# A change to a kernel

A Trainium2 kernel in raw Bass. Each change is traced through the code before it is run; then its result is given, and at the end why.

## The inputs

From the reference program:

~~~python
D_MODEL = 1024
BATCH = 1
SEQ = 512
DEPTH = 1
CTX_LEN = 256
GRID_W = 64
NORM_EPS = 1e-6
A_GROUPS = 8
A_WIDTH = 1024
A_GW = A_WIDTH // A_GROUPS
A_CHUNK = 128
B_HEADS = 8
B_HEAD_DIM = 128
B_WIDTH = B_HEADS * B_HEAD_DIM
B_CHUNK = 64
SHORT_CONV = 3
D_FF = 2816
FFN_CONV = 3
OFF_K = 0
OFF_V = OFF_K + B_WIDTH
OFF_BA = OFF_V + B_WIDTH
OFF_Q = OFF_BA + 4 * B_HEADS
OFF_Z = OFF_Q + B_WIDTH
OFF_U = OFF_Z + B_WIDTH
OFF_AV = OFF_U + A_WIDTH
OFF_GA = OFF_AV + A_WIDTH
OFF_GB = OFF_GA + D_MODEL
IN_COLS = OFF_GB + D_MODEL
STATE_COLS = OFF_Q
_first_inputs = first_inputs
_narrow_inputs = first_inputs
DEPTH_2 = 2
HEAD_DIM = 64
NA_HEADS = 8
NA_WIDTH = NA_HEADS * HEAD_DIM
WIN_R = 8
WIN_C = 16
GQA_Q_HEADS = 8
GQA_KV_HEADS = 2
GQA_GROUP = GQA_Q_HEADS // GQA_KV_HEADS
GQA_WIDTH = GQA_Q_HEADS * HEAD_DIM
GQA_KV_WIDTH = GQA_KV_HEADS * HEAD_DIM
Q_BLOCK = 128
ROPE_THETA = 10000.0
ROT_AXIS = HEAD_DIM // 2
EPS = 1e-6
KV_COLS = 2 * NA_WIDTH + 2 * GQA_KV_WIDTH
def setup_inputs(seed=0):
    out = dict(first_inputs(seed))
    for name, value in second_inputs(seed + 1).items():
        if name != "x":
            out[name + "_2"] = value
    return out
def setup_inputs(seed=0):
    import zlib
    import numpy as np
    out = dict(_drawn_inputs(seed))
    spreads = {}
    factors = {'ctx_2': 8.0,
     'b_ada_2': 8.0,
     'norm_g_2': 8.0,
     'q_norm_a_2': 8.0,
     'k_norm_a_2': 8.0,
     'q_norm_b_2': 8.0,
     'k_norm_b_2': 8.0,
     'rpb_2': 8.0}
    for name, (base, spread) in spreads.items():
        noise = np.random.default_rng([zlib.crc32(name.encode()), seed]).standard_normal(out[name].shape)
        drawn = base * np.exp(spread * noise) if base else spread * noise
        out[name] = jnp.asarray(drawn.astype(out[name].dtype))
    for name, factor in factors.items():
        out[name] = (out[name] * factor).astype(out[name].dtype)
    return out
~~~

## The kernel

This version passes the check below. Parts that the changes do not touch are left out, as marked.

~~~python
from contextlib import ExitStack
import concourse.bass as bass
import numpy as np
from concourse import mybir
F32 = mybir.dt.float32
ACT = mybir.ActivationFunctionType
ALU = mybir.AluOpType
AX_X = mybir.AxisListType.X
P = 128
D = 1024
KT = D // P
SEQ, CTX = 512, 256
# ... lines 13 to 15 left out
HEADS = 8
# ... lines 17 to 33 left out
FREE = 1
# ... lines 35 to 43 left out
T_VA = T_HEAD + 4 * HEADS
T_U = T_VA + 8
T_MERGE = T_U + 8
T_OUT = T_MERGE + 32
T_UP = T_OUT + 8
T_DOWN = T_UP + 2 * FT
T_B2 = T_DOWN + 24
L_VA, L_QK, L_BQK, L_VB, L_Z, L_MERGE, L_OUT, L_ALL = 0, 4, 12, 17, 18, 26, 50, 58
# ... lines 52 to 58 stand in the diff
N_Z, N_MERGE, N_OUT2, N_LAYER = 0, 4, 20, 29
QK_PAIRS, QK_FIRST = (6, 4), (0, 4)
def pair_at(l, stage):
    return N_MIX + N_UP + N_DOWN + N_LAYER * l + QK_PAIRS[l] + stage
def qk_at(l, p):
    return pair_at(l, p - QK_PAIRS[l])
def down_at(p, c):
    return N_MIX + N_UP + 3 * p + c
MOD_RING = 4
# ... lines 68 to 88 left out
def build(nc, a_stream, a_vecs, a_ident, a_con1, a_con2, a_x, a_ctx, a_ctx2, a_wba, a_lnrows, a_ws, a_bs, a_bias,
          a_mods, a_conds, a_out):
    ctx = ExitStack()
    with ctx:
        arena = ctx.enter_context(nc.sbuf_tensor("arena", [P, 53000], F32))
        psum = ctx.enter_context(nc.psum_tensor("psum", [P, 8, 512], F32))
        gc_rows = nc.dram_tensor("gc_rows", (2 * HEADS, TOK), F32).ap()
        sems = {}
        def s(name):
            if name not in sems:
                sems[name] = ctx.enter_context(nc.semaphore(name))
            return sems[name]
# ... lines 101 to 120 left out
        ones = keep.take(P)
        ring = keep.take(RING, SLOT)
        X = keep.take(KT, TOK)
        H = keep.take(KT, TOK)
# ... lines 125 to 134 left out
        OB = b1.take(HEADS, SEQ)
        U = b1.take(8, SEQ)
# ... lines 137 to 164 left out
        S = hp.take(2, 6, P)
# ... lines 166 to 171 left out
        first_sq = arena[:, S_AT:S_AT + 2 * TOK].rearrange("p (a b) -> p a b", a=2)
        pre_rows = flat2(ktok)[:, 0:SEQ]
        ba_rows = flat2(vtok)
# ... lines 175 to 180 stand in the diff
        vst = mp.take(5, XC)
        vsq = mp.take(D)
# ... lines 183 to 188 stand in the diff
        xp = Region(xp_at, 53000)
        mring = xp.take(MOD_RING, D)
# ... lines 191 to 197 left out
        HT = fp.take(4, 4, HALF)
        WS = fp.take(4, 4 * P)
# ... lines 200 to 208 left out
        OBm = [v.rearrange("p (k c) -> p k c", k=4)
               for v in (*(joins[:, D * n:D * n + D] for n in range(3)), lnrows[:, 0, :])]
        plain_sum = xp.take(SEQ)
        thirds = [*(arena[:, cf_at + n * 3 * HALF:cf_at + (n + 1) * 3 * HALF] for n in range(2)),
                  joins[:, 8 * HALF:11 * HALF], rest]
        GT = [[HT[:, n] for n in range(4)],
              [H[:, 4 * j:4 * j + 4, HALF * c:HALF * c + HALF] for j in range(2) for c in range(2)],
              [thirds[n].rearrange("p (k c) -> p k c", k=3) for n in (0, 1, 2, 3)]]
        plain_root = sqb[:, 0, 0:SEQ]
# ... lines 218 to 236 left out
        WS2 = late.take(4, 4 * P)
# ... lines 238 to 241 left out
        MG2 = arena[:, MG2_AT:MG2_AT + KT * TOK].rearrange("p (a b) -> p a b", a=KT)
# ... lines 243 to 311 left out
        def down_rows(c):
            return G[:, 8 * c:8 * c + 2 * DOWN_K[c]]
        def sums_of(v, kt, w):
            return [v[:, n * kt * w:(n + 1) * kt * w].rearrange("p (k c) -> p k c", k=kt) for n in range(4)]
        def quarters(v, kt, w):
            return [[v[:, kt * j:kt * j + kt, w * c:w * c + w] for c in range(2)] for j in range(2)]
# ... lines 318 to 330 left out
        def weights(pe, t, i=None, per=0):
            if i is None:
                pe.wait_ge(s(f"ring{t % RING}"), 16 * (t // RING + 1))
            else:
                pe.wait_ge(s(f"ring{t % RING}"), 16 * (t // RING + 1) + (16 * per // RING) * i)
            return ring[:, t % RING, :]
        @block.tensor
        def _(pe):
            def mm(out, lhsT, rhs, start=True, stop=True):
                return pe.matmul(out, lhsT, rhs, start=start, stop=stop, skip_group_check=True)
            def product(t, rhs, bank, ctx_bank=None, i=None, per=0, kt=KT, k0=0, first=True, last=True,
                        ready=None):
                w = weights(pe, t, i, per)
                for k in range(kt):
                    if ready is not None:
                        pe.wait_ge(s(ready[0]), ready[1] + k + 1)
                    wk = w[:, k * P:(k + 1) * P]
                    m = mm(psum[:, bank, 0:SEQ], wk, rhs[:, k0 + k, 0:SEQ], first and k == 0, last and k == kt - 1)
                    if ctx_bank is not None:
                        m = mm(psum[:, ctx_bank, 0:CTX], wk, rhs[:, k0 + k, SEQ:TOK], k == 0, k == kt - 1)
                m.then_inc(s("used"), 1)
# ... lines 352 to 378 left out
            def seven_products(n, banks, w1, w2, sums, kt, b, bt, input_sums, before=None, ready=None, second=None):
                x, y, z = banks
                a11, a12 = w1[:, 0:kt * P], w1[:, kt * P:2 * kt * P]
                part(x, a11, b[0][0], kt, True, False, ready).then_inc(s("seven"), 1)
                if before is not None:
                    before()
                    pe.wait_ge(s("join"), 3 * n - 1)
                pe.wait_ge(s(input_sums[0]), input_sums[1])
                pe.wait_ge(s("wsum"), 4 * n + 1)
                part(z, sums[:, 0], bt[0], kt, True, False).then_inc(s("seven"), 1)
                part(y, a12, b[1][0], kt, True, True, None if ready is None else (ready[0], ready[1] + kt))\
                    .then_inc(s("seven"), 1)
                if second is not None:
                    second()
                pe.wait_ge(s("wsum"), 4 * n + 2)
                pe.wait_ge(s("snap"), 3 * n + 1)
                if len(input_sums) == 3:
                    pe.wait_ge(s(input_sums[0]), input_sums[2])
                part(x, sums[:, 1], bt[1], kt, False, False).then_inc(s("seven"), 1)
                pe.wait_ge(s("wsum"), 4 * n + 3)
                pe.wait_ge(s("snap"), 3 * n + 2)
                part(z, sums[:, 3], b[1][1], kt, False, True).then_inc(s("seven"), 1)
                pe.wait_ge(s("wsum"), 4 * n + 4)
                pe.wait_ge(s("snap"), 3 * n + 3)
                part(x, sums[:, 2], bt[2], kt, False, False).then_inc(s("seven"), 1)
# ... lines 404 to 611 left out
            for hf in range(2):
                if hf:
                    pe.wait_ge(s("ob"), HEADS + FREE)
# ... lines 615 to 622 left out
            def latent_gate(g):
                pe.wait_ge(s("mixload"), 16 * 5)
                pe.wait_ge(s("vn"), XC)
                pe.wait_ge(s("va"), 8)
                if g >= 4:
                    pe.wait_ge(s("us"), 2 * (g - 4) + 1)
                for c in range(XC):
# ... lines 630 to 646 stand in the diff
                if 2 <= n < 6:
                    pe.wait_ge(s("u"), 2 * (n - 2) + 2 + 4)
                elif 6 <= n < 10:
# ... lines 650 to 680 stand in the diff
                    for b in range(2):
                        wk = weights(pe, T_UP + b)[:, k * P:(k + 1) * P]
                        m = mm(psum[:, b, halves[h]], wk, H[:, k, halves[h]], k == 0, k == KT - 1)
# ... lines 684 to 687 left out
            def up_pair(n, x, t, i=None, before=True):
                def ended():
# ... lines 690 to 696 stand in the diff
                for j in range(2):
                    up_pair(2 * i + 1 + j, 1 - j, T_UP + 4 + 2 * j, i)
            last_product(N_MIX + N_UP - 1, 4, weights(pe, T_UP + 2 * FT - 1), 4, HTq, 2)
            for p in range(4):
# ... lines 701 to 709 left out
                for c, kt in enumerate(DOWN_K):
# ... lines 711 to 713 left out
                    def add_part(to, w, moving):
                        for k in range(kt):
                            m = mm(at[to], w[:, k * P:(k + 1) * P], moving[:, k, :], to in (1, 3, 6, 7) and not c and not k,
# ... lines 717 to 719 left out
                        pe.wait_ge(s("G"), FT + 2)
                    add_part(1, w1[:, 0:kt * P], Gq[0][0]).then_inc(s("seven"), 1)
# ... lines 722 to 730 stand in the diff
                    add_part(6, WS[:, 1], GT[c][1]).then_inc(s("seven"), 1)
                    add_part(7, WS[:, 2], GT[c][2]).then_inc(s("seven"), 1)
                    if c < 2 or p == 3:
                        if c == 2:
                            pe.wait_ge(s("join"), 3 * down_at(p, 0) + 2)
                        add_part(4, w2[:, kt * P:2 * kt * P], GT[c][3]).then_inc(s("used"), 2)
# ... lines 737 to 831 left out
            for l in range(2):
# ... lines 833 to 844 left out
                for k in range(KT):
                    m = near_values(k, range(XC, CH), NORMED["4c" if l else "2c"])
                    if k == 2:
                        pe.wait_ge(s("sqsum"), SUMS[4] + 1 if l else SUMS[2])
                        mm(psum[:, 0, :], ones, sqb[:, 1, 0:SEQ]).then_inc(s("nsum"), 1)
                m.then_inc(s("out_part"), 1)
# ... lines 851 to 853 left out
                def rotate(r):
                    pe.wait_ge(s("b2_qk"), 13 * l + 8 + r + 1 + FREE)
# ... lines 856 to 859 left out
                def head_sum(n):
                    pe.wait_ge(s("b2_hsq"), 13 * l + n + 1)
                    pe.wait_ge(s("b2_hrn"), 13 * l + n + FREE)
# ... lines 863 to 867 left out
                Hq, HTl = quarters(H, 4, w), sums_of(HT2, 4, w)
                banks = (0, 2, 3), (1, 2, 3)
# ... lines 870 to 876 stand in the diff
                    pe.wait_ge(s("b2_raw"), 13 * l + max(n - 1, 0) + FREE)
                    product(T0 + L_QK + n, H, 2 * (n % 2), 2 * (n % 2) + 1)
                    if n:
                        head_sum(n - 1)
                if l:
                    pe.wait_ge(s("b2_raw"), 13 * l + 4 + FREE)
                def ended(p):
                    t = T0 + L_QK + QK_FIRST[l] + 2 * p + 1
                    last_product(qk_at(l, p), banks[qk_at(l, p) % 2][0], weights(pe, t), 4, HTl, 2)
                for p in range(QK_PAIRS[l]):
                    n, a = qk_at(l, p), QK_FIRST[l] + 2 * p
                    def before():
                        head_sum(a - 2)
                        ended(p - 1)
                    if p >= 2:
                        pe.wait_ge(s("b2_raw"), 13 * l + a - 2 + FREE)
# ... lines 893 to 896 left out
                pe.wait_ge(s("b2_raw"), 13 * l + 10 + FREE)
                pe.wait_ge(s("join"), 3 * n + 2)
# ... lines 899 to 924 left out
                pe.wait_ge(s("b2_raw"), 13 * l + 13 + FREE)
                pe.wait_ge(s("b2_vb"), l + 1)
                pe.wait_ge(s("b2_hrn"), 13 * l + 13 + FREE)
# ... lines 928 to 930 left out
                banks = (0, 2, 3), (1, 2, 3)
                ended = None
                def ends(n, w2, kt, bt, slots, input_sums=None):
                    return lambda: last_product(n, banks[n % 2][0], w2, kt, bt, slots, input_sums)
                for j in range(4):
# ... lines 936 to 938 left out
                    wa, wb = weights(pe, t), weights(pe, t + 1)
                    seven_products(n, banks[n % 2], wa, wb, WS2, 4, Hq, HTl, ("xsum", 4 * l + 4), ended)
                    ended = ends(n, wb, 4, HTl, 2)
                for m in range(4):
                    n, t = pair_at(l, N_MERGE) + 4 * m, T0 + L_MERGE + 6 * m
                    for q in range(2):
                        if m:
                            pe.wait_ge(s("b2_mm"), 20 * l + 5 * (m - 1) + 3 * q + 2 + FREE)
                        else:
                            pe.wait_ge(s("b2_z"), 8 * l + 6 + 2 * q + 4)
                        wa, wb = weights(pe, t + 2 * q), weights(pe, t + 2 * q + 1)
                        seven_products(n + q, banks[(n + q) % 2], wa, wb, WS2, 4, Hq, HTl, ("xsum", 4 * l + 4), ended)
                        ended = ends(n + q, wb, 4, HTl, 2)
                    for g in range(2):
                        pe.wait_ge(s("b2_tg"), 16 * l + 4 * m + 2 * g + 2 + FREE)
                        wo = weights(pe, t + 4 + g)
# ... lines 955 to 961 stand in the diff
                    n, t = pair_at(l, N_OUT2) + j, T0 + L_OUT + 2 * j
                    if j < 2:
                        pe.wait_ge(s("b2_mm"), 20 * l + 15 + 3 * j + 2 + FREE)
# ... lines 965 to 973 stand in the diff
                        if k == 2:
                            ended()
                        wk = w[:, k * P:(k + 1) * P]
                        mm(psum[:, slot2(2)[0], 0:SEQ], wk, MG2[:, k, 0:SEQ], k == 0, k == KT - 1)
                        m = mm(psum[:, slot2(2)[1], 0:CTX], wk, MG2[:, k, SEQ:TOK], k == 0, k == KT - 1)
                    m.then_inc(s("used"), 1)
                    w = weights(pe, T0 + L_OUT + 7)
# ... lines 981 to 983 left out
                    m.then_inc(s("out_part"), 1)
# ... lines 985 to 993 left out
        def _(act):
            for name in (
                "u", "b2_hrn", "b2_tg",
            ):
                act.nop().then_inc(s(name), START.get(name, FREE))
            f = act.activation
            def norm_root(n, parts, eps=vec("eps"), to=rnorm):
                act.preload_act_table_set("natural_log_exp_and_others")
                act.wait_ge(s("nsum"), ROOTS[n])
                for a, b, bank in parts:
                    m = f(to[:, a:b], psum[:, bank, 0:b - a], ACT.Ln, bias=eps, scale=1.0 / D)
                m.then_inc(s("nln"), 1)
                act.wait_ge(s("nln"), ROOTS[n])
                a = parts[0][0]
                f(to[:, a:b], to[:, a:b], ACT.Exp, scale=-0.5).then_inc(s("rnorm"), 1)
# ... lines 1009 to 1153 left out
            def snapshots(n, banks, snaps, w, after=True, ended=None, second=None):
                x, _, z = banks
                if after:
                    act.wait_ge(s("join"), 3 * n - 1)
# ... lines 1158 to 1167 left out
            def mix_ended(n):
                act.wait_ge(s("used"), T_U + 2 * n + 2)
                if n < 4:
                    f(U[:, 2 * n + 1, 0:HALF], psum[:, n % 2, 0:HALF], ACT.Gelu_apprx_tanh).then_inc(s("u"), 1)
# ... lines 1172 to 1178 stand in the diff
                          (lambda: mix_ended(n - 1)) if n else (lambda: row_squares(0)),
                          None if n else (lambda: (row_squares(1), row_squares(2))))
                if n == 0:
                    row_squares(3)
                if n < 4 or 8 <= n < 16:
                    if n < 4:
                        a, b, how, scale, done = U[:, 2 * n], U[:, 2 * n + 1], ACT.Gelu_apprx_tanh, 1.0, "u"
# ... lines 1186 to 1189 left out
                    act.wait_ge(s("join"), 3 * n + 2)
                    f(a, a, how, scale=scale).then_inc(s(done), 1)
                    act.wait_ge(s("join"), 3 * n + 3)
# ... lines 1193 to 1205 left out
            def up_tile(n, x, after=True):
                snapshots(N_MIX + n, (4 + x, 6, 7), snaps1, HALF, after)
                act.wait_ge(s("join"), 3 * (N_MIX + n) + 2)
# ... lines 1209 to 1290 left out
            for l in range(2):
# ... lines 1292 to 1295 left out
                if l:
                    norm_root("4c", ((SEQ, TOK, 1),))
                    norm_shift(NORMED["4c"], ((SEQ, TOK, 1),), adaT[:, 24:32, :])
                    norm_root(4, ((0, SEQ, 0),))
                norm_shift(NORMED[4 if l else 2], ((0, SEQ, 0),), adaT[:, 24 * l:24 * l + 8, :])
                act.preload_act_table_set("natural_log_exp_and_others")
                act.wait_ge(s("out_part"), 2 * l + 2)
                for c in range(XC, CH):
                    f(VAt[:, c, :], psum[:, value_bank(c), :], ACT.Copy).then_inc(s("b2_va"), 1)
                act.wait_ge(s("used"), T0 + L_VA + 4)
# ... lines 1306 to 1312 stand in the diff
                    square(n)
                    if n < QK_FIRST[l] - 1:
                        head_root(l, n)
                banks = (0, 2, 3), (1, 2, 3)
                for p in range(QK_PAIRS[l]):
                    n, a = qk_at(l, p), QK_FIRST[l] + 2 * p
# ... lines 1319 to 1336 left out
                banks = (0, 2, 3), (1, 2, 3)
                ended = None
                for j in range(4):
# ... lines 1340 to 1347 left out
                    def ended(x=banks[n % 2][0], used=T0 + L_Z + 2 * j + 2):
                        act.wait_ge(s("used"), used)
                        f(KA[:, 3, 0:w], psum[:, x, 0:w], ACT.Tanh, scale=0.5).then_inc(s("zt"), 1)
                for m in range(4):
                    n = pair_at(l, N_MERGE) + 4 * m
                    for q in range(2):
# ... lines 1354 to 1358 left out
                        def ended(q=q, x=banks[(n + q) % 2][0], used=T0 + L_MERGE + 6 * m + 2 * q + 2):
                            act.wait_ge(s("used"), used)
                            f(KA[:, 2 * q + 1, 0:w], psum[:, x, 0:w], ACT.Tanh, scale=0.5).then_inc(s("b2_tg"), 1)
                    for g in range(2):
                        snapshots(n + 2 + g, banks[(n + g) % 2], snaps2, w, True, ended)
                        ended = None
# ... lines 1365 to 1368 left out
        def _(dve):
# ... lines 1370 to 1374 left out
            tt, ts, stt = dve.tensor_tensor, dve.tensor_scalar, dve.scalar_tensor_tensor
# ... lines 1376 to 1602 left out
                                dve.tensor_copy(S[:, d, 1, :], psum[:, 2 + 2 * d, P:2 * P]).then_inc(s("S"), 1)
# ... lines 1604 to 1608 left out
            def mod_block(b, dst, conds, i=None, per=0):
                ready = 16 * (b // MOD_RING + 1)
# ... lines 1611 to 1623 left out
            def first_input_sum(v, kt, w, to):
                q = quarters(v, kt, w)
                tt(to[0], q[0][1], q[0][0], ALU.subtract).then_inc(s("hsum"), 1)
            def other_input_sums(v, kt, w, to, done):
                q = quarters(v, kt, w)
                tt(to[2], q[1][1], q[0][1], ALU.subtract).then_inc(s("hsum"), 1)
                dve.wait_ge(s("hsum"), done + 2)
                tt(to[1], to[2], q[0][0], ALU.add).then_inc(s("hsum"), 1)
                dve.wait_ge(s("hsum"), done + 3)
                tt(to[3], q[1][0], to[1], ALU.subtract).then_inc(s("hsum"), 1)
# ... lines 1634 to 1650 left out
            OB4, U4 = quarters(OB, 4, HALF), quarters(U, 4, HALF)
# ... lines 1652 to 1669 left out
            def latent_gate(g):
                gated = (mA, mB)[g % 2]
                dve.wait_ge(s("sp"), g + 1)
                if g >= 2:
                    dve.wait_ge(s("us"), 2 * (g - 2) + 2)
                stt(gated, psum[:, 4 + g % 4, :], 1.0, bsr[:, g, None, :].to_broadcast([P, XC, P]), ALU.mult, ALU.add)\
                    .then_inc(s("us"), 1)
                dve.wait_ge(s("us"), 2 * g + 1)
                dve.wait_ge(s("u"), g + 1 + 4)
                tt(U[:, g, :], U[:, g, :], gated, ALU.mult).then_inc(s("us"), 1)
            def mix_joins(n, a, b, mid=None):
                x = n % 2
                join_first(n, 2, snapsM, a[:, 0:HALF], HALF)
                if mid is not None:
                    mid()
                join_second(n, 3, snapsM, a[:, HALF:SEQ], HALF)
                join_fourth(n, x, snapsM, b[:, HALF:SEQ], HALF)
            def mods(m):
                for b in range(2 * m, 2 * m + 2):
                    mod_block(B_GATE1 + b, lambda x: modf[:, 32 + 2 * b + x:33 + 2 * b + x], ((0, 0),))
            def gate_value(j):
                n = 8 + j
                for h, (t, at) in enumerate(((turn_a, 0), (turn_b, 1))):
                    dve.wait_ge(s("gate_tanh"), 2 * j + h + 1)
                    dve.wait_ge(s("mb"), j + 1 + FREE)
                    v = MG[:, 2 * j + at, :]
                    stt(v, t[n % 2], 1.0, v, ALU.add, ALU.mult).then_inc(s("mb"), 1)
            def values_ended(n):
                dve.wait_ge(s("used"), T_U + 2 * n + 2)
                dve.tensor_copy(MG[:, 2 * (n - 4) + 1, 0:HALF], psum[:, n % 2, 0:HALF]).then_inc(s("mb"), 1)
            def add_mix(n, at, tile, v, lo, hi, value=None):
                g = OB[:, tile, lo:hi]
# ... lines 1702 to 1709 stand in the diff
            dve.wait_ge(s("mixload"), 16 * 5)
            for n in range(4):
                if n == 1:
                    row_norm(0)
                mix_joins(n, U[:, 2 * n], U[:, 2 * n + 1], (lambda: row_norm(1)) if n == 1 else None)
# ... lines 1715 to 1718 left out
            dve.wait_ge(s("hsum"), 4 + 3)
            tt(OBm[3], OB4[1][0], OBm[1], ALU.subtract).then_inc(s("hsum"), 1)
# ... lines 1721 to 1727 left out
            for j in range(4):
# ... lines 1729 to 1731 left out
                elif j >= 2:
                    gate_value(j - 2)
                    dve.wait_ge(s("mb"), 4 + 2 * (j - 1) + FREE)
# ... lines 1735 to 1744 left out
            for j in range(4):
# ... lines 1746 to 1748 left out
                if j >= 2:
                    dve.wait_ge(s("mg"), 2 * (j - 1) + FREE)
                else:
                    dve.wait_ge(s("mb"), 4 + 8 + FREE)
                mix_joins(n, a, b)
                dve.wait_ge(s("gate_tanh"), 8 + 2 * j + 2)
                dve.wait_ge(s("join"), 3 * n + 3)
# ... lines 1756 to 1763 stand in the diff
            ts(gate, modT[:, 16:24, :], 0.5, None, ALU.mult).then_inc(s("gate"), 1)
            dve.wait_ge(s("gate"), 1)
            dve.wait_ge(s("biased"), 2)
# ... lines 1767 to 1778 stand in the diff
                    ALU.mult, ALU.add).then_inc(s("xo"), 1)
                dve.wait_ge(s("xo"), k + 1 + h + 4)
                dve.wait_ge(s("sqsum"), SUMS[1] + h - 1)
                tt(sqb[:, 0, a:b], X[:, k, a:b], X[:, k, a:b], ALU.mult).then_inc(s("sq"), 1)
                dve.wait_ge(s("sq"), KT + h)
                tt(sqb[:, 1, a:b], sqb[:, 1, a:b], sqb[:, 0, a:b], ALU.add).then_inc(s("sqsum"), 1)
            dve.wait_ge(s("out_part"), 1)
            last_half(0)
            norm_scale("1a", ((0, CTX, 0),), range(3))
            dve.wait_ge(s("used"), T_OUT + KT)
# ... lines 1789 to 1791 left out
            def outer_up(n, x, a):
# ... lines 1793 to 1796 left out
                stt(c[:, :, 1:GRID_W], a[:, :, 0:GRID_W - 1], w0, c[:, :, 1:GRID_W], ALU.mult, ALU.add)\
                    .then_inc(s("ft"), 1)
                dve.wait_ge(s("ft"), 2 * n + 1)
                stt(c[:, :, 0:GRID_W - 1], a[:, :, 1:GRID_W], w2, c[:, :, 0:GRID_W - 1], ALU.mult, ALU.add)\
                    .then_inc(s("ft"), 1)
            HTq = [HT[:, n] for n in range(4)]
# ... lines 1803 to 1809 stand in the diff
            tt(G[:, 0, :], gl[:, 0, :], psum[:, 1, :], ALU.mult).then_inc(s("G"), 1)
            for b in range(2):
                mod_block(B_ADA + b, lambda x: adaf[:, 2 * b + x:2 * b + x + 1], ((0, 1), (1, 2)))
            def up_tile(n, x, m, i=None, last=False):
                dve.wait_ge(s("ft"), 2 * n + 2)
                join_first(N_MIX + n, 6, snaps1, up_a[:, 0:HALF], HALF)
                join_second(N_MIX + n, 7, snaps1, up_a[:, HALF:SEQ], HALF)
                dve.wait_ge(s("G"), n + 3)
                join_fourth(N_MIX + n, 4 + x, snaps1, up_b, HALF)
# ... lines 1819 to 1825 stand in the diff
                dve.wait_ge(s("used"), T_UP + 2 * n + 4)
                tt(G[:, bass.ds(n + 1, 1), 0:HALF], gl[:, x:x + 1, 0:HALF], psum[:, 4 + x:5 + x, 0:HALF], ALU.mult)\
# ... lines 1828 to 1839 left out
            def late_mod(b):
# ... lines 1841 to 1847 stand in the diff
            dve.wait_ge(s("G"), FT + 2)
# ... lines 1849 to 1859 left out
            for p in range(4):
# ... lines 1861 to 1865 left out
                tt(down_a[:, 0:HALF], psum[:, d, HALF:SEQ], snap_d, ALU.add).then_inc(s("join"), 1)
                dve.wait_ge(s("seven"), 6 * n + 5)
                tt(u2, psum[:, d + 2, 0:HALF], snap_d, ALU.add).then_inc(s("join"), 1)
                dve.wait_ge(s("join"), done + 2)
                tt(u4, psum[:, d + 1, HALF:SEQ], u2, ALU.add).then_inc(s("join"), 1)
                dve.wait_ge(s("join"), done + 3)
                tt(down_a[:, HALF:SEQ], psum[:, d + 1, 0:HALF], u4, ALU.add).then_inc(s("join"), 1)
                dve.wait_ge(s("seven"), 6 * n + 6)
                tt(u3, psum[:, d + 3, 0:HALF], u2, ALU.add).then_inc(s("join"), 1)
                dve.wait_ge(s("join"), done + 5)
                tt(down_b[:, HALF:SEQ], psum[:, d + 1, HALF:SEQ], u3, ALU.add).then_inc(s("join"), 1)
# ... lines 1877 to 1967 left out
            for l in range(2):
# ... lines 1969 to 1979 left out
                banks = (0, 2, 3), (1, 2, 3)
# ... lines 1981 to 1992 left out
                def ended(p):
# ... lines 1994 to 2026 left out
                banks = (0, 2, 3), (1, 2, 3)
                ended = None
# ... lines 2029 to 2031 left out
                for j in range(4):
# ... lines 2033 to 2045 left out
                    def ended(j=j, x=x):
                        dve.wait_ge(s("zt"), 8 * l + 2 * j + 2)
                        stt(KA[:, 3, w:2 * w], KA[:, 3, w:2 * w], 1.0, KA[:, 1, w:2 * w], ALU.add, ALU.mult)
                        stt(KA[:, 3, 0:w], KA[:, 3, 0:w], 1.0, psum[:, x, 0:w], ALU.add, ALU.mult).then_inc(s("zs"), 1)
                        dve.wait_ge(s("zs"), 8 * l + 2 * j + 2)
                        tt(ATT[:, 2 * j + 1, 0:2 * w], ATT[:, 2 * j + 1, 0:2 * w], KA[:, 3, 0:2 * w], ALU.mult)\
                            .then_inc(s("b2_z"), 1)
                def att_sums(g):
# ... lines 2054 to 2060 stand in the diff
                    done = 20 * l + 5 * m + FREE
                    for q in range(2):
                        x, y, z = banks[(n + q) % 2]
                        run(ended)
                        ended = None
# ... lines 2066 to 2068 left out
                        else:
                            dve.wait_ge(s("b2_mg"), 8 * l + 2 * (m - 1) + q + 1 + FREE)
# ... lines 2071 to 2079 left out
                    dve.wait_ge(s("b2_tg"), 16 * l + 4 * m + 4 + FREE)
                    dve.wait_ge(s("join"), 3 * (n + 2) + 2)
                    stt(m0[:, 0:2 * w], a0[:, 0:2 * w], 1.0, m0[:, 0:2 * w], ALU.add, ALU.mult).then_inc(s("b2_mm"), 1)
                    dve.wait_ge(s("join"), 3 * (n + 2) + 3)
                    stt(m1[:, w:2 * w], a1[:, w:2 * w], 1.0, m1[:, w:2 * w], ALU.add, ALU.mult)
                    dve.wait_ge(s("used"), T0 + L_MERGE + 6 * m + 5)
                    stt(m1[:, 0:w], a1[:, 0:w], 1.0, psum[:, x, 0:w], ALU.add, ALU.mult).then_inc(s("b2_mm"), 1)
# ... lines 2087 to 2095 left out
                    dve.wait_ge(s("join"), 3 * (n + 3) + 2)
                    stt(b0[:, 0:2 * w], b0[:, 0:2 * w], 1.0, t0[:, 0:2 * w], ALU.add, ALU.mult).then_inc(s("b2_mm"), 1)
                    dve.wait_ge(s("b2_mm"), done + 3)
                    tt(m0[:, 0:2 * w], m0[:, 0:2 * w], b0[:, 0:2 * w], ALU.add).then_inc(s("b2_mg"), 1)
                    dve.wait_ge(s("join"), 3 * (n + 3) + 3)
                    stt(b1[:, w:2 * w], b1[:, w:2 * w], 1.0, t1[:, w:2 * w], ALU.add, ALU.mult).then_inc(s("b2_mm"), 1)
                    dve.wait_ge(s("b2_mm"), done + 4)
                    tt(m1[:, w:2 * w], m1[:, w:2 * w], b1[:, w:2 * w], ALU.add).then_inc(s("merged"), 1)
                    def ended(m=m, x=x, done=done, m1=m1, b1=b1):
                        dve.wait_ge(s("used"), T0 + L_MERGE + 6 * m + 6)
# ... lines 2106 to 2112 stand in the diff
                run(ended)
                dve.wait_ge(s("hsum"), sums + 2)
                tt(Mt[1], Mt[2], Mq[0][0], ALU.add).then_inc(s("hsum"), 1)
                dve.wait_ge(s("hsum"), sums + 3)
                dve.wait_ge(s("b2_mg"), 8 * l + 8 + FREE)
                tt(Mt[3], Mq[1][0], Mt[1], ALU.subtract).then_inc(s("hsum"), 1)
# ... lines 2119 to 2129 left out
                def last_squares(n, a, b):
                    dve.wait_ge(s("b2_xo"), 2 * (KT - 1) + n + 8)
                    dve.wait_ge(s("sqsum"), SUMS[4] + n - 2)
                    tt(sqb[:, 0, a:b], X[:, KT - 1, a:b], X[:, KT - 1, a:b], ALU.mult).then_inc(s("sq"), 1)
# ... lines 2134 to 2178 left out
        def _(pool):
# ... lines 2180 to 2222 left out
            pool.wait_ge(s("ob"), HEADS + FREE)
# ... lines 2224 to 2229 left out
            def weight_sums(n, w1, w2, kt, to, after=True):
                a11, a12, a21, a22 = (w[:, kt * P * c:kt * P * c + kt * P] for w in (w1, w2) for c in range(2))
                sums = [to[:, v, 0:kt * P] for v in range(4)]
                if after:
                    pool.wait_ge(s("seven"), 6 * n - 4)
                add(sums[0], a21, a22, ALU.add).then_inc(s("wsum"), 1)
                pool.wait_ge(s("wsum"), 4 * n + 1)
                if after:
                    pool.wait_ge(s("seven"), 6 * n - 2)
                add(sums[1], sums[0], a11, ALU.subtract).then_inc(s("wsum"), 1)
                pool.wait_ge(s("wsum"), 4 * n + 2)
                if after:
                    pool.wait_ge(s("seven"), 6 * n - 1)
                add(sums[3], a12, sums[1], ALU.subtract).then_inc(s("wsum"), 1)
                if after:
                    pool.wait_ge(s("seven"), 6 * n)
# ... lines 2246 to 2252 stand in the diff
            def down_sums(n, w1, w2, kt):
                a11, a12, a21, a22 = (w[:, kt * P * c:kt * P * c + kt * P] for w in (w1, w2) for c in range(2))
                sums = [WS[:, v, 0:kt * P] for v in range(4)]
                pool.wait_ge(s("seven"), 6 * n - 2)
                add(sums[0], a21, a22, ALU.add).then_inc(s("wsum"), 1)
                pool.wait_ge(s("wsum"), 4 * n + 1)
                pool.wait_ge(s("seven"), 6 * n - 1)
                add(sums[1], sums[0], a11, ALU.subtract).then_inc(s("wsum"), 1)
                pool.wait_ge(s("wsum"), 4 * n + 2)
                add(sums[3], a12, sums[1], ALU.subtract).then_inc(s("wsum"), 1)
                pool.wait_ge(s("seven"), 6 * n)
                add(sums[2], a11, a21, ALU.subtract).then_inc(s("wsum"), 1)
# ... lines 2265 to 2284 left out
            for l in range(2):
                us, g = units(l), unit_base(l)
                w, T0 = half_of(l), T_B2 + L_ALL * l
                hq, to = quarters(H, 4, w), sums_of(HT2, 4, w)
# ... lines 2289 to 2475 left out
~~~

## The check

Each version is built for the chip and then run in the instruction-level simulator with its race detector on. The run must end, and the outputs must be finite and agree with the reference within bounds. A version can fail by a data race, a semaphore race, a deadlock, NaN or inf, wrong values, a read of memory that it has not written, or a refusal by the build. The simulator fills memory that was never written with NaN and refuses most reads of bytes that still belong to an earlier tile.

## Change 1, to the kernel above

~~~diff
--- before.py
+++ after.py
@@ -52,7 +52,7 @@
 T_ALL = T_B2 + 2 * L_ALL
 HALF = SEQ // 2
 WIDE = TOK // 2
-N_MIX = 20
+N_MIX, N_OUT1 = 23, 20
 N_UP = FT - 1
 N_DOWN = 12
 DOWN_K = 4, 4, 3
@@ -175,6 +175,7 @@
         gt = arena[:, M_at:M_at + 12 * CH * 16].rearrange("p (a c n) -> p a c n", a=12, c=CH)
         mp = Region(HERE + (HEADS + 16) * SEQ, 53000)
         lnrows = mp.take(2, D)
+        ws_at = mp.at
         wsT = mp.take(8, P)
         bsr = mp.take(8, P)
         vsum = mp.take(8)
@@ -183,6 +184,7 @@
         mA, mB, tA, tB = mp.take(SEQ), mp.take(SEQ), mp.take(SEQ), mp.take(SEQ)
         MG = VA.rearrange("p a (b c) -> p (a b) c", c=SEQ)
         turn_a, turn_b = (mA, mB), (tA, tB)
+        WSo = arena[:, ws_at:ws_at + 4 * 4 * P].rearrange("p (a b) -> p a b", a=4)
         WSm = arena[:, sqb_at:sqb_at + 4 * 4 * P].rearrange("p (a b) -> p a b", a=4)
         Hm = [v[:, 4 * j:4 * j + 4, SEQ:TOK] for v in (H, X) for j in range(2)]
         xp_at = 39100
@@ -630,17 +632,12 @@
                     m = mm(psum[:, 4 + g % 4, c * P:(c + 1) * P], VA[:, c, g * P:(g + 1) * P], wsT[:, g, :])
                 m.then_inc(s("sp"), 1)
             pe.wait_ge(s("va"), 4)
-            H4, OB4, U4 = (quarters(v, 4, HALF) for v in (H, OB, U))
-            mix = [(H4, Hm, 4)] * 4 + [(OB4, OBm, 8)] * 4 + [(H4, Hm, 4)] * 8 + [(U4, OBm, 12)] * 4
+            H4, OB4, U4, MG4 = (quarters(v, 4, HALF) for v in (H, OB, U, MG))
+            mix = [(H4, Hm, 4)] * 4 + [(OB4, OBm, 8)] * 4 + [(H4, Hm, 4)] * 8 + [(U4, OBm, 12)] * 4 + [(MG4, Hm, 16)] * 3
             def mix_ended(n):
                 last_product(n, n % 2, weights(pe, T_U + 2 * n + 1), 4, mix[n][1], 2)
             for n in range(N_MIX):
                 b, bt, sums = mix[n]
-                def before():
-                    mix_ended(n - 1)
-                    if n == 4:
-                        for g in range(4, 8):
-                            latent_gate(g)
                 def second():
                     for g in range(4):
                         latent_gate(g)
@@ -650,31 +647,43 @@
                     pe.wait_ge(s("mb"), n - 6 + 1 + FREE)
                 elif 10 <= n < 18:
                     pe.wait_ge(s("gate_tanh"), 2 * (n - 10) + 2)
-                elif n >= 18:
+                elif 18 <= n < 22:
                     pe.wait_ge(s("mg"), 2 * (n - 18) + 2 + FREE)
+                elif n == 22:
+                    pe.wait_ge(s("xo"), 2 + 4)
                 if n == 16:
                     pe.wait_ge(s("us"), 2 * 8)
-                seven_products(n, (n % 2, 2, 3), weights(pe, T_U + 2 * n), weights(pe, T_U + 2 * n + 1), WSm, 4, b, bt,
+                if n == N_OUT1:
+                    pe.wait_ge(s("mg"), 4 + FREE)
+                def before():
+                    mix_ended(n - 1)
+                    if n == 4:
+                        for g in range(4, 8):
+                            latent_gate(g)
+                    if n == N_OUT1:
+                        pe.wait_ge(s("mg"), 8 + FREE)
+                seven_products(n, (n % 2, 2, 3), weights(pe, T_U + 2 * n), weights(pe, T_U + 2 * n + 1),
+                               WSm if n < N_OUT1 else WSo, 4, b, bt,
                                ("hsum", sums - 3, sums), before if n else None, None, second if n == 3 else None)
-            mix_ended(N_MIX - 1)
             halves = slice(0, CTX), slice(CTX, SEQ)
             def half_sum(h):
                 pe.wait_ge(s("sqsum"), SUMS[1] + h)
                 mm(psum[:, 4 + h, 0:CTX], ones, sqb[:, 1, halves[h]]).then_inc(s("nsum"), 1)
-            for j in range(KT):
-                pe.wait_ge(s("xo"), j - 3 + 4)
-                if j < KT - 1:
-                    product(T_OUT + j, MG, 4 + j % 4, None, ready=None if j else ("mg", FREE))
-                    continue
-                w = weights(pe, T_OUT + j)
+            def half_out(bank, h):
+                w = weights(pe, T_OUT + KT - 1)
                 for k in range(KT):
-                    m = mm(psum[:, 7, halves[0]], w[:, k * P:(k + 1) * P], MG[:, k, halves[0]], k == 0, k == KT - 1)
-                m.then_inc(s("out_part"), 1)
-                for k in range(KT):
-                    m = mm(psum[:, 2, halves[1]], w[:, k * P:(k + 1) * P], MG[:, k, halves[1]], k == 0, k == KT - 1)
-                    if k == 4:
+                    m = mm(psum[:, bank, halves[h]], w[:, k * P:(k + 1) * P], MG[:, k, halves[h]], k == 0, k == KT - 1)
+                    if h and k == 4:
                         half_sum(0)
-                m.then_inc(s("used"), 1)
+                return m
+            w = weights(pe, T_OUT + KT - 2)
+            for k in range(KT):
+                m = mm(psum[:, 6, :], w[:, k * P:(k + 1) * P], MG[:, k, :], k == 0, k == KT - 1)
+                if k == 1:
+                    mix_ended(N_MIX - 1)
+            m.then_inc(s("used"), 1)
+            half_out(7, 0).then_inc(s("out_part"), 1)
+            half_out(2, 1).then_inc(s("used"), 1)
             for h in range(2):
                 for k in range(KT):
                     pe.wait_ge(s("H"), NORMED[("1a", "1b")[h]] + k + 1)
@@ -690,7 +699,7 @@
                     last_product(N_MIX + n - 1, 5 - x, weights(pe, t - 1, i, 4), 4, HTq, 2)
                 pe.wait_ge(s("G"), n + 2)
                 seven_products(N_MIX + n, (4 + x, 6, 7), weights(pe, t, i, 4), weights(pe, t + 1, i, 4), WS, 4, H4, HTq,
-                               ("hsum", 13, 16), ended if before else None)
+                               ("hsum", 17, 20), ended if before else None)
             HTq = [HT[:, n] for n in range(4)]
             up_pair(0, 0, T_UP + 2, before=False)
             with pe.Fori(0, (N_UP - 1) // 2) as i:
@@ -722,9 +731,9 @@
                     add_part(2, w1[:, kt * P:2 * kt * P], Gq[1][0]).then_inc(s("seven"), 1)
                     pe.wait_ge(s("wsum"), 4 * n + 3)
                     add_part(3, WS[:, 3], Gq[1][1]).then_inc(s("seven"), 1)
-                    pe.wait_ge(s("hsum"), 16 + 4 * c + 1)
+                    pe.wait_ge(s("hsum"), 20 + 4 * c + 1)
                     add_part(5, WS[:, 0], GT[c][0]).then_inc(s("seven"), 1)
-                    pe.wait_ge(s("hsum"), 16 + 4 * c + 4)
+                    pe.wait_ge(s("hsum"), 20 + 4 * c + 4)
                     pe.wait_ge(s("wsum"), 4 * n + 4)
                     if c == 2 and p < 3:
                         add_part(4, w2[:, kt * P:2 * kt * P], GT[c][3]).then_inc(s("used"), 2)
@@ -870,7 +879,7 @@
                 pe.wait_ge(s("b2_va"), CH * l + CC)
                 if l == 0:
                     pe.wait_ge(s("sq"), PRODUCTS[2] + 2 * KT)
-                    mm(psum[:, 0, :], ones, plain_sum).then_inc(s("nsum"), 1)
+                    mm(psum[:, 1 - qk_at(0, 0) % 2, :], ones, plain_sum).then_inc(s("nsum"), 1)
                 for n in range(QK_FIRST[l]):
                     if n == 1:
                         pe.wait_ge(s("b2_va"), CH * l + CH)
@@ -955,7 +964,7 @@
                         Ag = quarters(ATT[:, PAIRS * g:PAIRS * g + PAIRS], 2, w)
                         At = sums_of(ATT_T[:, g], 2, w)
                         seven_products(n + 2 + g, banks[(n + g) % 2], wo[:, 0:SEQ], wo[:, SEQ:2 * SEQ], WS2, 2, Ag, At,
-                                       ("hsum", 28 + 12 * l + 4 * g + 4), ended)
+                                       ("hsum", 32 + 12 * l + 4 * g + 4), ended)
                         ended = ends(n + 2 + g, wo[:, SEQ:2 * SEQ], 2, At, 1)
                 Mq, Mt = quarters(MG2, 4, w), sums_of(HT2, 4, w)
                 for j in range(4 - (l == 0)):
@@ -965,9 +974,9 @@
                     else:
                         pe.wait_ge(s("b2_xo"), 16 * l + (2 - l) * 2 * (j - 1) + 8)
                     wa, wb = weights(pe, t), weights(pe, t + 1)
-                    seven_products(n, banks[n % 2], wa, wb, WS2, 4, Mq, Mt, ("hsum", 28 + 12 * l + 9, 28 + 12 * l + 11),
+                    seven_products(n, banks[n % 2], wa, wb, WS2, 4, Mq, Mt, ("hsum", 32 + 12 * l + 9, 32 + 12 * l + 11),
                                    ended, None if j else ("b2_mg", 8 * l + FREE))
-                    ended = ends(n, wb, 4, Mt, 2, 28 + 12 * l + 12)
+                    ended = ends(n, wb, 4, Mt, 2, 32 + 12 * l + 12)
                 if l == 0:
                     w = weights(pe, T0 + L_OUT + 6)
                     for k in range(KT):
@@ -1172,7 +1181,7 @@
                 elif 8 <= n < 16:
                     to = turn_b[n % 2] if n < 12 else OB[:, 2 * (n - 12) + 1]
                     f(to[:, 0:HALF], psum[:, n % 2, 0:HALF], ACT.Tanh, scale=0.5).then_inc(s("gate_tanh"), 1)
-                if n == 15:
+                if n == N_MIX - 1:
                     act.dma_start(X[:, :, SEQ:TOK], a_ctx2).then_inc(s("b2load"), 16)
             for n in range(N_MIX):
                 snapshots(n, (n % 2, 2, 3), snapsM, HALF, n > 0,
@@ -1306,7 +1315,7 @@
                 for c in range(XC):
                     f(VAt[:, c, :], psum[:, value_bank(c), :], ACT.Copy).then_inc(s("b2_va"), 1)
                 if l == 0:
-                    norm_root(3, ((0, SEQ, 0),), to=plain_root)
+                    norm_root(3, ((0, SEQ, 1 - qk_at(0, 0) % 2),), to=plain_root)
                 def square(j):
                     head_square(l, j, KQ[:, j:j + 1, :] if j < 12 else KB[:, None, :])
                 for n in range(QK_FIRST[l]):
@@ -1702,8 +1711,7 @@
                 stt(v[:, lo:hi], g, 1.0, v[:, lo:hi] if value is None else value, ALU.add, ALU.mult).then_inc(s("ma"), 1)
                 dve.wait_ge(s("ma"), 3 * (n - 16) + at + FREE)
                 m = tt(MG[:, tile, lo:hi], MG[:, tile, lo:hi], v[:, lo:hi], ALU.add)
-                if at != 2:
-                    m.then_inc(s("mg"), 1)
+                m.then_inc(s("mb" if at == 2 else "mg"), 1)
             def mix_last(n):
                 dve.wait_ge(s("used"), T_U + 2 * n + 2)
                 add_mix(n, 3, 2 * (n - 16) + 1, turn_b[n % 2], 0, HALF, psum[:, n % 2, 0:HALF])
@@ -1756,8 +1764,20 @@
                 dve.wait_ge(s("mb"), 4 + 2 * (j + 1) + FREE)
                 add_mix(n, 1, 2 * j, a, 0, SEQ)
                 add_mix(n, 2, 2 * j + 1, b, HALF, SEQ)
-                mods(12 + j)
-            mix_last(N_MIX - 1)
+                if j < 3:
+                    mods(12 + j)
+            MG4 = quarters(MG, 4, HALF)
+            dve.wait_ge(s("mg"), 7 + FREE)
+            dve.wait_ge(s("mb"), 12 + 4 + FREE)
+            first_input_sum(MG, 4, HALF, Hm)
+            tt(Hm[2], MG4[1][1], MG4[0][1], ALU.subtract).then_inc(s("hsum"), 1)
+            mix_last(N_OUT1 - 1)
+            dve.wait_ge(s("hsum"), 12 + 2)
+            tt(Hm[1], Hm[2], MG4[0][0], ALU.add).then_inc(s("hsum"), 1)
+            dve.wait_ge(s("hsum"), 12 + 3)
+            dve.wait_ge(s("mg"), 8 + FREE)
+            tt(Hm[3], MG4[1][0], Hm[1], ALU.subtract).then_inc(s("hsum"), 1)
+            mods(15)
             add_bias(B_NORM2, modT, "b_mod", 16, 8, 1)
             add_bias(B_ADA, modT, "b_mod", 24, 24, 1)
             dve.wait_ge(s("biased"), 1)
@@ -1767,12 +1787,28 @@
             gatef = gate.rearrange("p k c -> p (k c)")
             squares_begin(1)
             gain_times_scale(1, vec("norm2", 0, 8), modT[:, 32:40, :])
-            for k in range(KT - 1):
-                dve.wait_ge(s("used"), T_OUT + k + 1)
-                stt(X[:, k, 0:SEQ], psum[:, 4 + k % 4, :], gatef[:, 2 * k:2 * k + 1], X[:, k, 0:SEQ],
-                    ALU.mult, ALU.add).then_inc(s("xo"), 1)
+            def add_out(k, v, a, b):
+                return stt(X[:, k, a:b], v, gatef[:, 2 * k:2 * k + 1], X[:, k, a:b], ALU.mult, ALU.add)
+            def out_squares(k):
                 dve.wait_ge(s("xo"), k + 1 + 4)
                 squares_add(1, k, SEQ)
+            for j in range(3):
+                n, k = N_OUT1 + j, 2 * j
+                a, b = turn_a[j % 2], turn_b[j % 2]
+                if j == 2:
+                    dve.wait_ge(s("xo"), 2 + 4)
+                mix_joins(n, a, b)
+                dve.wait_ge(s("join"), 3 * n + 2)
+                add_out(k, a, 0, SEQ).then_inc(s("xo"), 1)
+                dve.wait_ge(s("join"), 3 * n + 3)
+                add_out(k + 1, b[:, HALF:SEQ], HALF, SEQ)
+                out_squares(k)
+                dve.wait_ge(s("used"), T_OUT + k + 2)
+                add_out(k + 1, psum[:, n % 2, 0:HALF], 0, HALF).then_inc(s("xo"), 1)
+                out_squares(k + 1)
+            dve.wait_ge(s("used"), T_OUT + KT - 1)
+            add_out(KT - 2, psum[:, 6, :], 0, SEQ).then_inc(s("xo"), 1)
+            out_squares(KT - 2)
             def last_half(h):
                 k, a, b = KT - 1, CTX * h, CTX * h + CTX
                 stt(X[:, k, a:b], psum[:, 2 if h else 7, a:b], gatef[:, 2 * k:2 * k + 1], X[:, k, a:b],
@@ -1803,7 +1839,7 @@
             dve.wait_ge(s("H"), NORMED["1b"] + 4)
             first_input_sum(H, 4, HALF, HTq)
             dve.wait_ge(s("H"), NORMED["1b"] + KT)
-            other_input_sums(H, 4, HALF, HTq, 12)
+            other_input_sums(H, 4, HALF, HTq, 16)
             outer_up(0, 0, psum[:, 0, :])
             dve.wait_ge(s("fg"), 1)
             dve.wait_ge(s("used"), T_UP + 2)
@@ -1819,7 +1855,7 @@
                 if last:
                     first_input_sum(down_rows(0), 4, HALF, GT[0])
                     dve.wait_ge(s("used"), T_UP + 2 * n + 4)
-                    other_input_sums(down_rows(0), 4, HALF, GT[0], 16)
+                    other_input_sums(down_rows(0), 4, HALF, GT[0], 20)
                 outer_up(n + 1, x, up_a)
                 dve.wait_ge(s("fg"), n + 2)
                 tt(G[:, bass.ds(n + 1, 1), HALF:SEQ], gl[:, x:x + 1, HALF:SEQ], up_b[:, None, :], ALU.mult)
@@ -1841,7 +1877,7 @@
                 mod_block(B_ADA + b, lambda x: adaf[:, 2 * b + x:2 * b + x + 1], ((0, 1), (1, 2)))
             def part_sums(c):
                 first_input_sum(down_rows(c), DOWN_K[c], HALF, GT[c])
-                other_input_sums(down_rows(c), DOWN_K[c], HALF, GT[c], 16 + 4 * c)
+                other_input_sums(down_rows(c), DOWN_K[c], HALF, GT[c], 20 + 4 * c)
             part_sums(1)
             late_mod(42)
             late_mod(43)
@@ -2054,7 +2090,7 @@
                     a, to = ATT[:, PAIRS * g:PAIRS * g + PAIRS], sums_of(ATT_T[:, g], 2, w)
                     dve.wait_ge(s("b2_z"), 8 * l + 4 * g + 4 + 4)
                     first_input_sum(a, 2, w, to)
-                    other_input_sums(a, 2, w, to, 28 + 12 * l + 4 * g)
+                    other_input_sums(a, 2, w, to, 32 + 12 * l + 4 * g)
                 Mt = sums_of(HT2, 4, w)
                 for m in range(4):
                     n = pair_at(l, N_MERGE) + 4 * m
@@ -2106,7 +2142,7 @@
                         stt(b1[:, 0:w], b1[:, 0:w], 1.0, psum[:, x, 0:w], ALU.add, ALU.mult).then_inc(s("b2_mm"), 1)
                         dve.wait_ge(s("b2_mm"), done + 5)
                         tt(m1[:, 0:w], m1[:, 0:w], b1[:, 0:w], ALU.add).then_inc(s("b2_mg"), 1)
-                Mq, sums = quarters(MG2, 4, w), 28 + 12 * l + 8
+                Mq, sums = quarters(MG2, 4, w), 32 + 12 * l + 8
                 first_input_sum(MG2, 4, w, Mt)
                 dve.wait_ge(s("merged"), 4 * l + 4)
                 tt(Mt[2], Mq[1][1], Mq[0][1], ALU.subtract).then_inc(s("hsum"), 1)
@@ -2246,7 +2282,7 @@
                 add(sums[2], a11, a21, ALU.subtract).then_inc(s("wsum"), 1)
             for n in range(N_MIX):
                 t = T_U + 2 * n
-                weight_sums(n, weights(pool, t), weights(pool, t + 1), 4, WSm, n > 0)
+                weight_sums(n, weights(pool, t), weights(pool, t + 1), 4, WSm if n < N_OUT1 else WSo, n > 0)
                 if 5 <= n < 19:
                     for b in range(2 * n - 6, 2 * n - 4):
                         load_mod(b, b % MOD_RING)
~~~

### Trace

1. Hunks in order.
- N_MIX becomes 23 and N_OUT1 = 20.
- `ws_at` and `WSo` alias 2048 floats over wsT and bsr.
- PE gains three paired products for out tiles 0 to 5; tile 6 goes to bank 6, tile 7 to banks 7 and 2.
- hsum constants rise by 4 in the up, down, attention and out stages.
- The plain-norm sum moves to bank `1 - qk_at(0, 0) % 2`, and ACT's `norm_root(3)` follows it.
- ACT's X context DMA moves from n == 15 to n == 22.
- `add_mix` with at == 2 now increments mb.
- DVE builds Hm from MG, delays mods(15), and joins pairs through `add_out`.
- Pool uses WSo for n >= 20.

2. Weight numbers. T_MERGE = T_U + 8 and T_OUT = T_U + 40, so n = 20, 21, 22 take T_OUT + 0..5. `mix_ended(22)` brings used to T_U + 46 = T_OUT + 6. Tile 6 gives T_OUT + 7, which is DVE's `T_OUT + KT - 1`, and the second half of tile 7 gives T_OUT + 8. The DVE waits T_OUT + k + 2 are T_OUT + 2, 4, 6. A slot's first 4*P columns hold K tiles 0..3 and the rest K tiles 4..7, which is the a11/a12 split. The numbers agree.

3. Do the MG operands exist when PE reads them? mg counts at 1 and 3, two per n, so 8 in all. n = 20 waits mg 4 and, by `18 <= n < 22`, mg 6: tiles 0..3 columns 0:HALF are written, and bank 0, read by `mix_last(18)`, is free. `before()` runs `mix_ended(19)` and then waits mg 8, ahead of the y product that reads tiles 4..7 columns 0:HALF. The z product on b[1][1] reads columns HALF:SEQ of tiles 4..7. In the odd tiles those come from at == 2, and DVE waits mb 16 + FREE before its hsum 13. mb stood at 12 after the gate values (`4 + 8 + FREE`), and four at == 2 increments give 16.

4. Could those waits form a cycle? DVE needs mg 7 and mb 16, issues hsum 13 and 14, then `mix_last(19)` waits used T_U + 40. PE reaches `mix_ended(19)` after only the first part of n = 20, before any hsum wait. DVE then reaches mg 8 and hsum 15 and 16, and PE's `hsum 13` and `hsum 16` pass. Pool for n = 20 waits seven 116, 118, 119, 120; PE issues the first five of those six increments of n = 19 before its own wait on wsum 4n + 4, and nothing there needs Pool's n = 20. No cycle.

5. Hm lies in the context columns of H and X, last read by n = 15. DVE writes it after results of n = 16..18, so PE is past that. The context DMA into X must therefore come after n = 22, and `if n == N_MIX - 1` waits used T_OUT + 6 first. Is that call ever made on ACT? The loop passes `mix_ended(n - 1)`, covering up to 21. A call for 22 must stand after the loop, in lines 1193 to 1205, which are left out, and the diff adds none. If it is absent, b2load lacks 16 and its waiters hang; the printed lines do not decide it.

6. WSo. wsT is 8*128 = 1024 floats and bsr 1024, so 2048 exactly, ending where vsum begins. wsT is read by PE's latent gates, the last within n = 4. bsr is read by DVE, finished at us 16, which PE awaits at n = 16. Pool's first WSo write follows seven 116 from n = 19. WSm stays free for `squares_begin(1)`, which follows DVE's used wait for n = 19. Whether another live view lies over wsT rests on unprinted lines.

7. PSUM in the new tail. Banks 4 to 7 were gate banks and are released by us 16. n = 22 starts on bank 0 after xo 6, the increment on `add_out(1)`, which read bank 0. n = 21 starts on bank 1 after mg 8, when `mix_last(19)` has read it. Tile 6 in bank 6 touches nothing of n = 22. Does `half_out(2, 1)` overwrite bank 2 while `join_first(22, 2, ...)` reads it? `mix_ended(22)` comes earlier on PE, and its product adds into bank 0, which `join_fourth` must already have read. The wait inside `last_product` is left out, but the same call has to protect bank x for every n; `join_first` precedes `join_fourth` on DVE, whose queue the Trainium skill gives as strict FIFO. Bank 4 for `half_sum(0)` is free as well.

8. DVE loop. j = 0 uses mA and tA, j = 1 uses mB and tB, j = 2 uses mA and tA again after xo 6, so both readers have finished. `add_out(k, a)` waits join 3n + 2 (both halves of a), and the half from b waits 3n + 3. The un-incremented half write is followed by an incremented `add_out(k + 1, ..., 0, HALF)`, and `out_squares(k + 1)` waits on it: xo 1..7 plus 4, as `last_half` expects. The Trainium skill's warning that DRAIN does not make a same-engine read-after-write safe applies, and an interposed `out_squares` plus the semaphore answers it. Every `add_out` has one PSUM input at most.

9. hsum. The out stage adds 4: base 12 to 16. Up waits 17 and 20, down bases are 20, 24, 28, ending at 32, and attention begins at 32. PE and DVE constants match.

10. Parity. qk_at(0,0) is 23 + 21 + 12 = 56, even, so x is bank 0 and the plain sum goes to bank 1; ACT reads bank 1. Formerly 53, x bank 1 and sum in bank 0. Layer 1 starts at 85. N_LAYER = 29 meant both parities already occurred, one per layer. The tile-6 product of the last stage uses `slot2(2)`, left out; layer 0's last pair there is 84, x bank 0 where it was 1. Nothing printed shows a clash.

11. Pool's sums for up pair 0 go to WS, whose address and guards are left out; the mix buffers now live longer, until n = 22. Mod blocks: mods(15) keeps order 30, 31, and their loads come at n = 18.

12. Weighing. No printed line fails. The riskiest new access is the X context DMA against Hm, closed by used T_OUT + 6 provided ACT makes the call for n = 22; a hang is the main alternative, then a race over an unprinted overlay. The forecast is that it passes.

Verdict before the run: it passes the check (chance of passing: 64 in 100).

### Result

The version passed the check. It also gave the right result on a Trainium2 chip.

## Why change 1 passed

A near version failed with a data race:

~~~text
PsumBankConflict: PSUM bank conflict (core 0): Activation READ(psum) and the earlier PE WRITE(psum) both use PSUM bank 0, partitions 0-31, and nothing orders them: the earlier instruction is PE instruction #6122 and engine Activation is only synchronized with PE instructions through #6118.
Prior Instruction I-7562 :  PE Matmult out=[dt.float32@psum_set:[[4096, 128], [1, 384]]] in=[dt.float32@arena_set+13175:[[53000, 128], [1, 384]], dt.float32@arena_set+1015:[[53000, 128], [1, 128]]] start_tensor_calc=False stop_tensor_calc=False tile_size=(128, 128) tile_position=(0, 0)  update:S[seven]++1
[cut]
~~~

From that version to this one:

~~~diff
--- before.py
+++ after.py
@@ -880,5 +880,5 @@
                 if l == 0:
                     pe.wait_ge(s("sq"), PRODUCTS[2] + 2 * KT)
-                    mm(psum[:, 0, :], ones, plain_sum).then_inc(s("nsum"), 1)
+                    mm(psum[:, 1 - qk_at(0, 0) % 2, :], ones, plain_sum).then_inc(s("nsum"), 1)
                 for n in range(QK_FIRST[l]):
                     if n == 1:
@@ -1316,5 +1316,5 @@
                     f(VAt[:, c, :], psum[:, value_bank(c), :], ACT.Copy).then_inc(s("b2_va"), 1)
                 if l == 0:
-                    norm_root(3, ((0, SEQ, 0),), to=plain_root)
+                    norm_root(3, ((0, SEQ, 1 - qk_at(0, 0) % 2),), to=plain_root)
                 def square(j):
                     head_square(l, j, KQ[:, j:j + 1, :] if j < 12 else KB[:, None, :])
~~~

The easiest place to break was the bank of layer 0's plain-norm sum. `QK_FIRST` is 0 for layer 0, so the first pair of `seven_products` follows that matmul on PE, and no printed wait between them covers ACT's read of the sum.

`qk_at(0, 0)` is `N_MIX + N_UP + N_DOWN`: formerly 20 + 21 + 12 = 53, now 23 + 21 + 12 = 56. With `banks = (0, 2, 3), (1, 2, 3)` the pair's x bank moved from 1 to 0. In the kernel before the change, odd parity kept the fixed bank 0 clear.

The near version kept bank 0. Its message shows an ACT read against a PE write of 384 columns in bank 0 carrying `seven`, which fits the pair's first x part. ACT was synchronized only through #6118, likely the sum's matmul, and the write is #6122, likely the last of four K tiles. The rule comes from the message: one bank, two engines, nothing orders them. The Trainium skill's PSUM page agrees.

`1 - qk_at(0, 0) % 2` gives bank 1 to both the matmul and `norm_root(3)`. The first pair uses banks 0, 2 and 3. The next pair uses bank 1, but the first pair's `snap` waits likely hold PE until ACT is past the `nln` wait behind its Ln reads; the body of `snapshots` is left out.

The trace in hindsight. The forecast was right. Step 10 decided it: 56 is even, x is bank 0, and the sum and ACT's read go to bank 1. It did not say what an unmoved sum would have met, namely an unordered overwrite, and step 12 named the X context DMA as riskiest instead. 

Step 5 rested on a call in left-out lines; the pass indicates that ACT does start the context load. Steps 6 and 11 left overlays over unprinted memory open, and the run reported no race there. Step 7 relied on left-out waits in `last_product`; the simulator found no conflict in bank 2. The right result on the chip is a separate run and agrees.

To carry over. When a change shifts a global product index whose parity picks PSUM banks, recompute the parity at each later use and look for any fixed bank number read by another engine just before, as with the plain-norm sum here.
